# A change to a kernel

A Trainium2 kernel in raw Bass. Each change is traced through the code before it is run; then its result is given, and at the end why.

## The inputs

From the reference program:

~~~python
D_MODEL = 1024
BATCH = 1
SEQ = 2048
DEPTH = 1
DEC_BATCH = 8
DEC_SEQ = 16
PAST_LEN = 512
CHUNK = 64
HEAD_DIM = 64
N_FOX_HEADS = 8
FOX_WIDTH = N_FOX_HEADS * HEAD_DIM
SSM_CH_PER_GROUP = 16
SSM_GROUPS = 16
SSM_WIDTH = SSM_GROUPS * SSM_CH_PER_GROUP
SSM_STATE = 64
N_MEM_HEADS = 4
MEM_WIDTH = N_MEM_HEADS * HEAD_DIM
N_MEM = 256
MIX_WIDTH = FOX_WIDTH + SSM_WIDTH + MEM_WIDTH
Q_BLOCK = 128
EPS = 1e-6
IN_SIZES = (FOX_WIDTH, FOX_WIDTH, FOX_WIDTH, FOX_WIDTH, N_FOX_HEADS, SSM_WIDTH, SSM_WIDTH, MEM_WIDTH, MEM_WIDTH)
IN_COLS = 4 * FOX_WIDTH + N_FOX_HEADS + 2 * SSM_WIDTH + 2 * MEM_WIDTH
kernel_name = "hybrid_fox_s5_memory_stream_step"
~~~

The reference program's inputs, by name, type and shape:

~~~text
x_prompt: float32 [1, 2048, 1024]
x_sample: float32 [8, 16, 1024]
mem_prompt: float32 [1, 256, 1024]
cache_fox_k: float32 [1, 8, 512, 8, 64]
cache_fox_v: float32 [1, 8, 512, 8, 64]
cache_fox_logf: float32 [1, 8, 512, 8]
state_ssm_re: float32 [1, 8, 16, 64]
state_ssm_im: float32 [1, 8, 16, 64]
cache_mem_k: float32 [1, 8, 256, 4, 64]
cache_mem_v: float32 [1, 8, 256, 4, 64]
norm_g: float32 [1, 1024]
w_in: float32 [1, 1024, 3080]
b_forget: float32 [1, 8]
fox_q_norm: float32 [1, 64]
fox_k_norm: float32 [1, 64]
ssm_a_re: float32 [1, 16, 64]
ssm_a_im: float32 [1, 16, 64]
ssm_log_dt: float32 [1, 16]
ssm_b_re: float32 [1, 16, 64, 16]
ssm_b_im: float32 [1, 16, 64, 16]
ssm_c_re: float32 [1, 16, 16, 64]
ssm_c_im: float32 [1, 16, 16, 64]
ssm_d: float32 [1, 16, 16]
w_glu: float32 [1, 256, 256]
b_glu: float32 [1, 256]
mem_norm: float32 [1, 1024]
w_mem_kv: float32 [1, 1024, 512]
mem_q_norm: float32 [1, 64]
mem_k_norm: float32 [1, 64]
w_out: float32 [1, 1024, 1024]
~~~

## The kernel

This version passes the check below. Parts that the changes do not touch are left out, as marked.

~~~python
from contextlib import ExitStack
import numpy as np
import concourse.bass as bass
from concourse import mybir
P = 128
D_MODEL = 1024
KC = D_MODEL // P
SEQ = 2048
DEC_BATCH = 8
DEC_SEQ = 16
TOKENS = SEQ + DEC_BATCH * DEC_SEQ
TILES = TOKENS // P
PROMPT_TILES = SEQ // P
PAST = 512
HD = 64
FOX_HEADS = 8
FOX = FOX_HEADS * HD
GROUPS = 16
CH = 16
SSM = GROUPS * CH
STATE = 64
MEM_HEADS = 4
MEM = MEM_HEADS * HD
N_MEM = 256
# ... lines 25 to 38 left out
AX = mybir.AxisListType
class Place:
    def __init__(self, nc, stack, prefix):
        self.nc, self.stack, self.prefix, self.sems = nc, stack, prefix, []
        stack.callback(self.clear)
# ... lines 44 to 47 left out
    def sb(self, name, shape, dt=F32):
        return self.stack.enter_context(self.nc.sbuf_tensor(f"{self.prefix}_{name}", shape, dt))
    def ps(self, name, shape, dt=F32):
        return self.stack.enter_context(self.nc.psum_tensor(f"{self.prefix}_{name}", shape, dt))
    def sem(self, name):
        self.sems.append(self.nc.alloc_semaphore(name=f"{self.prefix}_{name}"))
        return self.sems[-1]
def fl(ap):
    return ap.bitcast(F32)
# ... lines 57 to 64 left out
MEM_TILE = TILES
PARTS = ((0, 3), (3, 6), (6, 8))
class Room:
    def __init__(self, ap):
        self.ap, self.at = ap, 0
# ... lines 70 to 81 left out
        tiles = [PROMPT_TILES] + list(range(PROMPT_TILES)) if p != "memkv" else [MEM_TILE, MEM_TILE + 1]
# ... lines 83 to 88 left out
def projection_order(items, visits, behind, beside):
    order = [("weights_in", 0), ("x", 0), ("weights", 0, 0), ("weights", 0, 1), ("weights", 0, 2)]
    behind = list(behind)
    n_of = [sum(1 for w in visits[:v] if w[0] == p) for v, (p, _, _) in enumerate(visits)]
    def slot(v):
        if behind and v >= behind[0][0]:
            order.extend(behind.pop(0)[1])
    for v, (p, t, j) in enumerate(visits):
        first = v == 0 or visits[v - 1][0] != p
        last = v + 1 == len(visits) or visits[v + 1][0] != p
        for part in range(3):
# ... lines 100 to 120 left out
    for _, steps in behind:
        order.extend(steps)
    return order
class Slots:
    def __init__(self):
        self.steps = {}
# ... lines 127 to 146 left out
    at = 0
# ... lines 148 to 225 left out
def sample_steps(s, start):
# ... lines 227 to 232 left out
    for b in range(DEC_BATCH):
        at = start + 6 + PERIOD * b
# ... lines 235 to 245 left out
        s.put(at + 11, "smp_probs_read", b)
        s.put(at + 11, "smp_turn_rest", b)
        s.put(at + 12, "smp_rest_read", b)
        s.put(at + 13, "smp_values", b)
# ... lines 250 to 256 stand in the diff
    pass_start = {p: next(v for v, x in enumerate(visits) if x[0] == p) for p in PASSES}
    prep, main = state_steps()
    behind = [(3, s) for s in prep]
    behind += [(pass_start["keys"] + (1 if n < 5 else 2), s) for n, s in enumerate(main)]
# ... lines 261 to 269 left out
    order = projection_order(items, visits, behind, beside)
    def upto(v, passes, each=1):
        return sum(each if isinstance(each, int) else each[p] for p, _, _ in visits[:max(v + 1, 0)] if p in passes)
# ... lines 273 to 301 left out
    NX = sum(1 for p, _, _ in items if p == "state")
    def turned_loads(j):
        return sum(1 for i in range(NX, j + 1) if i % 3 == j % 3)
    def natural(v):
        p, t, _ = visits[v]
# ... lines 307 to 324 left out
        return sum(len(natural_of[w]) for w in range(v + 1) if w % 2 == b)
    def turned_stored_upto(v, b):
        return sum(1 for w in range(v + 1) if w % 2 == b and visits[w][0] in HEADS)
    L = 16
    PAIRS = GROUPS // 2
    NB = SEQ // L
# ... lines 331 to 337 left out
    RE, IM = 0, 1
# ... lines 339 to 343 left out
    KT = PAST // P
    HP, MP = FOX_HEADS // 2, MEM_HEADS // 2
    MROWS = MEM_HEADS * T
    KEYS = PAST + T
    with ExitStack() as stack:
# ... lines 349 to 355 stand in the diff
        xs = a.sb("xs", [P, 3, 2, KC, P], F32R)
        x_turned = a.sb("x_turned", [P, 2, D_MODEL])
        turned = x_turned[:, :, :].rearrange("p u (h t) -> p u h t", t=P)
        work = a.sb("work", [P, D_MODEL])
        sq, qn = work[:, 0:FOX], work[:, FOX:2 * FOX]
        parts = a.sb("parts", [P, 2, FOX_HEADS, 2 * HD])
# ... lines 362 to 367 left out
        bias = a.sb("bias", [P, FOX_HEADS])
# ... lines 369 to 373 left out
        s_const, s_norm, s_gain = a.sem("const"), a.sem("norm"), a.sem("gains")
# ... lines 375 to 383 left out
        s_tr, s_tev = a.sem("turned"), a.sem("turned_read")
# ... lines 385 to 387 left out
        r.at = 17152 + 4352
# ... lines 389 to 397 left out
        scan, before = r.take(2, PAIRS, NBS, at=scan_at), r.take(2, PAIRS, NBS, at=scan_at + 2 * PAIRS * NBS)
# ... lines 399 to 402 left out
        dt, decay, theta, turns, ang, ang2, mag, cos, sin, den, rden, am1, zr, zi, x1, x2 = (
# ... lines 404 to 436 left out
        kc, vc, mk, mv = r.take(KT, FOX), r.take(KT, FOX), r.take(N_MEM // P, MEM), r.take(N_MEM // P, MEM)
# ... lines 438 to 440 left out
        top, negmax, dens, rdens, mneg, mden, mrden = (r.take(2) for _ in range(7))
        probs, mprobs = r.take(KEYS), r.take(N_MEM, rows=MROWS)
        pt, ptn, mpt = r.take(KT, P), r.take(P), r.take(2, MROWS)
# ... lines 444 to 446 left out
        t_ps, s_ps, n_ps = b_ps[0:2], b_ps[2], tr_ps[1][:, :, :].rearrange("p c t -> p (c t)")
# ... lines 448 to 461 left out
        def _(sp):
            for what, *n in order:
# ... lines 464 to 484 left out
                if what == "parameters":
                    with nc.allow_non_contiguous_dma(reason="parameters: a thousand words each"):
# ... lines 487 to 497 left out
                        if n[0] == 2:
                            for k, c in enumerate((I["ssm_c_re"], I["ssm_c_im"])):
                                for twice in range(2):
                                    sp.dma_start(craw[:, k, :, twice, :],
                                                 c[0].rearrange("(i g) p n -> (g p) i n", i=2)).then_inc(s_load, 16)
                        if n[0] == 3:
                            sp.dma_start(skip.rearrange("q g p -> q (g p)"),
                                         I["ssm_d"][0].rearrange("g p -> (g p)").partition_broadcast(CH)).then_inc(s_load, 16)
                            for k, h in enumerate((I["state_ssm_re"], I["state_ssm_im"])):
                                sp.dma_start(hraw[:, k, :], h[0].rearrange("b (g r) n -> (b g) (r n)", r=2)).then_inc(s_load, 16)
                if what == "early_in":
# ... lines 509 to 515 stand in the diff
                    qa, ka, qb, kb = (fl(x[:, :]) for x in K.first_head)
                    dst, src = ((qa[:, :], D.q[0, :, 0:SEQ]), (ka[0:HD, :], D.k[0, 0:HD, 0:SEQ]),
                                (ka[HD:P, :], D.k[0, 0:HD, 0:SEQ]), (qb[0:HD, :], D.q[0, 0:HD, 0:SEQ]),
                                (kb[0:HD, :], D.k[0, HD:P, 0:SEQ]), (kb[ROW_C:ROW_C + 2, :], D.decay[:, 0, :]))[k]
# ... lines 520 to 529 left out
                if what == "turned_in" and n[0] >= NX:
# ... lines 531 to 536 left out
                    first = next(i for i in range(NX) if items[i][1] == t)
# ... lines 538 to 549 left out
                if what == "turn" and visits[n[0]][0] in HEADS:
                    v = n[0]
                    p, t, _ = visits[v]
# ... lines 553 to 664 left out
        def _(pe):
# ... lines 666 to 1455 left out
        def _(pool):
            G = nc.gpsimd
# ... lines 1458 to 1468 left out
            for what, *n in order:
# ... lines 1470 to 1478 left out
                if what == "first" and visits[n[0]][0] in HEADS:
                    v = n[0]
                    p, t, _ = visits[v]
# ... lines 1482 to 1490 left out
                if what == "s5_toep_zero":
                    pool.wait_ge(s_sg, 16)
                    G.memset(toep, 0.0).then_inc(s_zeroed, 1)
                if what == "decay_in":
                    s5_done(pool)
                    G.memset(tri, -1.0).then_inc(s_ones, 1)
                    G.memset(ones, -1.0).then_inc(s_ones, 1)
                    G.memset(sones, 1.0).then_inc(s_ones, 1)
                    pool.wait_ge(s_ones, 3)
                    G.affine_select(out=tri, in_=tri, compare_op=ALU.is_ge, fill=0.0,
                                    base=0, pattern=[[1, P]], channel_multiplier=-1).then_inc(s_ones, 2)
                if what == "early_fill":
# ... lines 1503 to 1513 stand in the diff
                    for x in (vn, dec, qblk, mqblk, ptn):
                        G.memset(x, 0.0).then_inc(s_zero, 1)
                    G.memset(sel, 0.0).then_inc(s_zero, 1)
                    G.memset(rep[:, :, :], 0.0).then_inc(s_zero, 1)
                    pool.wait_ge(s_zero, 7)
                    G.affine_select(out=sel, in_=sel, compare_op=ALU.not_equal, fill=1.0, base=0,
# ... lines 1520 to 1647 stand in the diff
            load(fl(qb[h][0:HD, :]), D.q[head, 0:HD, 0:SEQ])
            load(fl(kb[h][0:HD, :]), D.k[head, HD:P, 0:SEQ])
            load(fl(kb[h][ROW_C:ROW_C + 2, :]), D.decay[:, head, :])
        def load_values(sp, head):
            h, i = head % 2, head // 2
# ... lines 1653 to 1677 stand in the diff
                sp.dma_start(K.w_raw[:, c, :], w_out[c * P:(c + 1) * P, :]).then_inc(K.s_w[c], 16)
            for h in range(FOX_HEADS):
                sp.dma_start(D.fox[SEQ:, h * HD:(h + 1) * HD].rearrange("(b t) d -> b t d", t=DEC_SEQ),
                             D.wide[:, h * DEC_SEQ:(h + 1) * DEC_SEQ, h * HD:(h + 1) * HD]).then_inc(s_gather, 16)
            for h in range(MEM_HEADS):
                sp.dma_start(D.mem[SEQ:, h * HD:(h + 1) * HD].rearrange("(b t) d -> b t d", t=DEC_SEQ),
# ... lines 1684 to 1688 left out
            for head in range(FOX_HEADS - 2, FOX_HEADS):
                store(sp, head)
            sp.wait_ge(s_gather, 16 * (FOX_HEADS + MEM_HEADS))
            for c in range(KC):
                sp.wait_ge(K.s_w[c], 16)
            for h in range(2):
# ... lines 1695 to 1862 stand in the diff
        a = Place(nc, stack, "out")
        w_hi, w_lo = a.sb("w_hi", [P, KC, D_MODEL], F32R), a.sb("w_lo", [P, KC, D_MODEL], F32R)
        s_wh, s_wl = a.sem("w_hi"), a.sem("w_lo")
        x, ssm = a.sb("x", [P, 2, D_MODEL]), a.sb("ssm", [P, 2, KS, P])
        fox, mem = a.sb("fox", [P, 2, 2, FOX]), a.sb("mem", [P, 2, 2, MEM])
# ... lines 1868 to 1872 left out
        s_in, s_store = ([a.sem(f"{k}{i}") for i in range(2)] for k in ("in", "stored"))
# ... lines 1874 to 1876 left out
        LOADS = 5
        block = stack.enter_context(nc.Block())
        PARTS = ((0, 4), (6, 8), (4, 6))
        def tiles(eng, body):
# ... lines 1881 to 1887 left out
        def rows(array, sample, t):
# ... lines 1889 to 1892 left out
        def _(sp):
# ... lines 1894 to 1923 left out
        def _(pool):
# ... lines 1925 to 1931 left out
        def _(pe):
            pe.sem_inc(s_xt, 4)
            def turn(t, u):
# ... lines 1935 to 1957 left out
        def _(act):
            def split(t, u):
# ... lines 1960 to 1976 left out
        def _(dve):
            def split(t, u):
# ... lines 1979 to 2000 left out
    K, D = Names(), Names()
# ... lines 2002 to 2005 left out
        D.q, D.k = scratch("q", (FOX_HEADS, P, TOKENS)), scratch("k", (FOX_HEADS, P, TOKENS))
        D.mq, D.mk = scratch("mq", (MEM_HEADS, P, TOKENS)), scratch("mk", (MEM_HEADS, P, N_MEM))
        D.q_s, D.mq_s = scratch("q_s", (P, FOX)), scratch("mq_s", (P, MEM))
        D.decay, D.decay_s = scratch("decay", (2, FOX_HEADS, SEQ)), scratch("decay_s", (DEC_BATCH, FOX_HEADS, PAST + DEC_SEQ))
        D.fox_gate, D.mem_gate = scratch("fox_gate", (TOKENS, FOX)), scratch("mem_gate", (TOKENS, MEM))
        D.fox, D.mem = scratch("fox", (TOKENS, FOX)), scratch("mem", (TOKENS, MEM))
        D.wide, D.mwide = scratch("wide", (DEC_BATCH, P, FOX)), scratch("mwide", (DEC_BATCH, MEM_HEADS * DEC_SEQ, MEM))
        D.ssm = scratch("ssm", (SSM, TOKENS))
        D.xt, D.sg = scratch("xt", (TILES + 2, P, 2, KC, P)), scratch("sg", (P, 2, 8, TOKENS // 8))
        D.ssm_in, D.ssm_out = scratch("ssm_in", (8, SSM, TOKENS // 8)), scratch("ssm_out", (8, SSM, TOKENS // 8))
        x, xs = I["x_prompt"].rearrange("b s d -> (b s) d"), I["x_sample"].rearrange("b s d -> (b s) d")
        D.x, D.xs = x, xs
        D.y = O["y_prompt"].rearrange("b s d -> (b s) d")
        D.ys = O["y_sample"].rearrange("b s d -> (b s) d")
        D.cache_k = I["cache_fox_k"][0].rearrange("b t h d -> b t (h d)")
        D.cache_v = I["cache_fox_v"][0].rearrange("b t h d -> b t (h d)")
        D.cache_mk = I["cache_mem_k"][0].rearrange("b t h d -> b t (h d)")
        D.cache_mv = I["cache_mem_v"][0].rearrange("b t h d -> b t (h d)")
        D.cache_logf = I["cache_fox_logf"][0]
        D.o_k = O["fox_k_prompt"].rearrange("l b t h d -> (l b t) (h d)")
        D.o_v = O["fox_v_prompt"].rearrange("l b t h d -> (l b t) (h d)")
        D.o_k_s = O["fox_k_sample"].rearrange("l b t h d -> (l b t) (h d)")
        D.o_v_s = O["fox_v_sample"].rearrange("l b t h d -> (l b t) (h d)")
        D.o_logf = O["fox_logf_prompt"].rearrange("l b t h -> (l b t) h")
        D.o_logf_s = O["fox_logf_sample"].rearrange("l b t h -> (l b t) h")
        D.o_mk = O["mem_k_prompt"].rearrange("l b t h d -> (l b t) (h d)")
        D.o_mv = O["mem_v_prompt"].rearrange("l b t h d -> (l b t) (h d)")
        mem = I["mem_prompt"].rearrange("b s d -> (b s) d")
# ... lines 2034 to 2037 left out
        D.rows_of = rows_of
        K.ident, K.identb, K.causal = a.sb("ident", [P, P]), a.sb("identb", [P, P], BF16), a.sb("causal", [P, P], BF16)
        K.neghalf, K.one = a.sb("neghalf", [P, FOX_HEADS]), a.sb("one", [P, 1])
        K.logits = a.sb("logits", [P, TILES * FOX_HEADS])
        K.place = a
        K.s_early, K.s_early_fill = a.sem("early"), a.sem("early_fill")
# ... lines 2044 to 2074 left out
~~~

## The check

Each version is built for the chip and then run in the instruction-level simulator with its race detector on. The run must end, and the outputs must be finite and agree with the reference within bounds. A version can fail by a data race, a semaphore race, a deadlock, NaN or inf, wrong values, a read of memory that it has not written, or a refusal by the build. The simulator fills memory that was never written with NaN and refuses most reads of bytes that still belong to an earlier tile.

## Change 1, to the kernel above

~~~diff
--- before.py
+++ after.py
@@ -250,7 +250,7 @@
         s.put(at + 14, "smp_out", b)
         s.put(at + 15, "smp_values_in", b + 1)
         s.put(at + 15, "smp_store", b)
-ROW_C, ROW_MAX = HD, 96
+ROW_C = HD
 def before_attention(nc, K, D, I, O):
     items, visits = projection_visits()
     NV = len(visits)
@@ -349,7 +349,7 @@
         a = Place(nc, stack, "in")
         with ExitStack() as mixer:
             s5_room = Place(nc, mixer, "s5").sb("room", [P, ROOM])
-        K.first_head = [K.place.sb(k, [n, SEQ], F32R) for k, n in (("qa", P), ("ka", P), ("qb", ROW_MAX + 1), ("kb", ROW_MAX + 1))]
+        K.first_head = [K.place.sb(k, [n, SEQ], F32R) for k, n in (("qa", P), ("ka", P), ("qb", ROW_C + 2), ("kb", ROW_C + 2))]
         late_room = a.sb("late", [P, ROOM - 4 * SEQ])
         wh, wl = a.sb("wh", [P, KC, WIDE], F32R), a.sb("wl", [P, KC, WIDE], F32R)
         raw = a.sb("raw", [P, KC, WIDE])
@@ -509,7 +509,7 @@
                     k = n[0]
                     if k == 0:
                         s5_done(sp)
-                        sp.wait_ge(K.s_early_fill, 4)
+                        sp.wait_ge(K.s_early_fill, 1)
                         for b in range(2):
                             sp.wait_ge(s_tout[b], 16 * turned_stored_upto(pass_start["memkv"] - 1, b))
                         sp.wait_ge(s_decay, 16 * 2)
@@ -1503,11 +1503,7 @@
                     s5_done(pool)
                     pool.wait_ge(s_hr, heads_upto(NV - 1))
                     pool.wait_ge(s_sel, 4)
-                    _, _, qb, kb = (fl(x[:, :]) for x in K.first_head)
-                    G.memset(kb[ROW_C:ROW_MAX, :], 0.0).then_inc(K.s_early_fill, 1)
-                    G.memset(kb[ROW_MAX:ROW_MAX + 1, :], 1.0).then_inc(K.s_early_fill, 1)
-                    G.memset(qb[ROW_C:ROW_MAX, :], 0.0).then_inc(K.s_early_fill, 1)
-                    pool.wait_ge(K.s_early_fill, 3)
+                    qb = fl(K.first_head[2][:, :])
                     G.memset(qb[ROW_C:ROW_C + 2, :], 1.0).then_inc(K.s_early_fill, 1)
                 if what == "smp_fill":
                     s5_done(pool)
@@ -1520,128 +1516,139 @@
                                     pattern=[[-1, FOX_HEADS], [0, T]], channel_multiplier=1).then_inc(s_sel, 2)
                     G.affine_select(out=rep[:, :, :], in_=rep[:, :, :], compare_op=ALU.not_equal, fill=1.0, base=0,
                                     pattern=[[0, FOX_HEADS], [-1, T]], channel_multiplier=1).then_inc(s_sel, 2)
-class Block512:
-    def __init__(self, head, kind, b, out):
-        self.head, self.h, self.kind, self.b, self.out = head, head % 2, kind, b, out
-        fox = kind == "fox"
-        self.key_blocks = 4 * (b + 1) if fox else N_MEM // P
-        self.groups = []
-        for r in range(4):
-            keys = (4 * b + r + 1) * P if fox else N_MEM
-            self.groups += [(r, k0, min(512, keys - k0)) for k0 in range(0, keys, 512)]
-        self.tops = len(self.groups) // 4
-    def first_query(self, k):
-        return max(0, k - 4 * self.b) * P if self.kind == "fox" else 0
-    def diagonal(self, k):
-        return self.kind == "fox" and k >= 4 * self.b
-LEAD = 4
-LAG = 1
-def attention_schedule(blocks, per_head):
-    steps = [(s, k) for s, b in enumerate(blocks) for k in range(b.key_blocks)]
-    start = [steps.index((s, 0)) for s in range(len(blocks))]
-    todo = [(s, n) for s, b in enumerate(blocks) for n in range(len(b.groups))]
-    width = [blocks[s].groups[n][2] for s, n in todo]
-    total = [sum(len(b.groups) for b in blocks[:s + 1]) for s in range(len(blocks))]
-    order, done, rows = [], 0, 0
-    def maximum():
-        nonlocal done
-        s, n = todo[done]
-        order.append(("max", s, n))
-        done += 1
-    def turn_rows():
-        nonlocal rows
-        while rows < len(blocks) and total[rows] <= done:
-            order.append(("row", rows))
-            rows += 1
-    def value(v):
-        order.append(("value",) + steps[v])
-        if v + 1 == len(steps) or steps[v + 1][1] == 0:
-            order.append(("copy", steps[v][0]))
-        if v and steps[v][1] == 0:
-            order.append(("turn", steps[v][0] - 1))
-    while done < total[0]:
-        maximum()
-    turn_rows()
-    for g in range(2):
-        order.append(("keys",) + steps[g])
-    order += [("low",) + steps[0], ("split", 0)]
-    debt = 0
-    for g in range(len(steps)):
-        debt += max((sum(width[done:total[s]]) - debt) / (max(start[s] - LEAD, g) - g + 1)
-                    for s in range(len(blocks))) if done < len(todo) else 0
-        ready = rows < len(blocks) and total[rows] <= done
-        if ready and g + 2 < len(steps) and steps[g + 2][0] == rows and steps[g + 2][1] == 0:
-            turn_rows()
-            ready = False
-        if g + 2 < len(steps):
-            order.append(("keys",) + steps[g + 2])
-        if g + 2 + LEAD in start[per_head::per_head]:
-            order.append(("split", start.index(g + 2 + LEAD)))
-        if ready:
-            turn_rows()
-        must = max([total[s] for s in range(len(blocks)) if start[s] - LEAD <= g], default=0)
-        while done < len(todo) and (done < must or debt >= width[done]):
-            debt = max(0, debt - width[done])
-            maximum()
-        if g - LAG >= 2 and steps[g - LAG - 1][1] == 0:
-            order.append(("norm", steps[g - LAG - 2][0]))
-        if g + 1 < len(steps):
-            order.append(("low",) + steps[g + 1])
-        if g >= LAG:
-            value(g - LAG)
-    for v in range(len(steps) - LAG, len(steps)):
-        value(v)
-    last = len(blocks) - 1
-    return order + [("turn", last), ("norm", last)]
+class Tile:
+    def __init__(self, kind, t):
+        self.kind, self.t = kind, t
+        self.blocks = t + 1 if kind == "fox" else N_MEM // P
+        self.banks = -(-self.blocks // 4)
+        self.lane = t % 2
+class Round:
+    def __init__(self, head, tiles, group):
+        self.head, self.tiles, self.group = head, tiles, group
+        self.banks = []
+        for x in tiles:
+            if x.kind == "fox":
+                self.banks += [[(x, k, min(4, x.blocks - k), 0)] for k in range(0, x.blocks, 4)]
+        mem = [x for x in tiles if x.kind == "mem"]
+        if mem:
+            self.banks.append([(x, 0, x.blocks, x.blocks * i) for i, x in enumerate(mem)])
+        self.blocks = [(x, k0 + j, i, at + j) for i, bank in enumerate(self.banks)
+                       for x, k0, n, at in bank for j in range(n)]
+        self.turns = [self.blocks[i:i + 4] for i in range(0, len(self.blocks), 4)]
+GROUPS_OF_ROUNDS = (
+    (((12,), ()), ((13,), ())), (((14,), ()), ((15,), ())),
+    (((8,), (0, 1)), ((9,), (2, 3))), (((10,), (4, 5)), ((11,), (6, 7))),
+    (((4, 5), ()), ((6, 7), ())), (((0, 1, 2, 3), ()),))
+def attention_rounds():
+    rounds, groups = [], []
+    for head in range(FOX_HEADS):
+        for group in GROUPS_OF_ROUNDS:
+            mine = [Round(head, [Tile("fox", t) for t in fox] + [Tile("mem", t) for t in mem], len(groups))
+                    for fox, mem in group]
+            slot = 0
+            for r in mine:
+                r.slot0 = slot
+                slot += len(r.blocks)
+            groups.append(mine)
+            rounds += mine
+    return rounds, groups
+def attention_order(rounds):
+    last = {n: r.group for n, r in enumerate(rounds) if n + 1 == len(rounds) or rounds[n + 1].group != r.group}
+    order = []
+    def some(what, n, at):
+        if 0 <= n < len(rounds):
+            have = len(rounds[n].turns if what == "turn" else rounds[n].banks)
+            order.extend((what, n, i) for i in at if i < have)
+    for n in range(len(rounds) + 5):
+        some("scores", n, (0,))
+        some("exp", n - 1, (2, 3))
+        some("turn", n - 2, (2, 3))
+        if n - 4 in last:
+            order.append(("back", last[n - 4]))
+        if n - 3 in last:
+            order.append(("values", last[n - 3]))
+        some("scores", n, (1, 2))
+        some("turn", n - 1, (0,))
+        some("scores", n, (3,))
+        some("turn", n - 1, (1,))
+        some("exp", n, (0, 1))
+    return order
 def prompt_attention(nc, K, D, w_out):
     NPAIR = FOX_HEADS // 2
     MQ = SEQ // 2
-    PB = 8
-    PER_HEAD = 6
-    blocks = [Block512(head, kind, b, out) for head in range(FOX_HEADS) for kind, b, out in
-              (("fox", 0, 0), ("fox", 1, 1), ("mem", 0, 4), ("fox", 2, 2), ("mem", 1, 5), ("fox", 3, 3))]
-    order = attention_schedule(blocks, PER_HEAD)
-    BLOCKS = len(blocks)
-    numbers = {e: m for m, e in enumerate(e for e in order if e[0] in ("max", "row"))}
-    step0 = [sum(b.key_blocks for b in blocks[:s]) for s in range(BLOCKS + 1)]
+    RING = 5
+    TURNS = 2
+    LANE = HD + 2
+    rounds, groups = attention_rounds()
+    order = attention_order(rounds)
+    SLOTS = max(sum(len(r.blocks) for r in g) for g in groups)
+    bank0, turn0 = ([sum(len(x(r)) for r in rounds[:n]) for n in range(len(rounds) + 1)]
+                    for x in (lambda r: r.banks, lambda r: r.turns))
+    first_round = [next(n for n, r in enumerate(rounds) if r.head == h) for h in range(FOX_HEADS)] + [len(rounds)]
+    first_group = [rounds[n].group for n in first_round[:-1]] + [len(groups)]
+    group_end = [max(n for n, r in enumerate(rounds) if r.group == d) + 1 for d in range(len(groups))]
+    ready, parts_ready = {}, {}
+    count = partial = 0
+    for n, r in enumerate(rounds):
+        for i, bank in enumerate(r.banks):
+            x, k0, blocks, _ = bank[0]
+            if x.banks > 1:
+                partial += 1
+            if k0 + blocks == x.blocks:
+                count += 1
+            parts_ready[n, i] = partial
+            for j in range(i + 1):
+                if r.banks[j][0][0] is x:
+                    ready[n, j] = count
+    def pairs(d):
+        found = []
+        for r in groups[d]:
+            for s, (x, k, _, _) in enumerate(r.blocks):
+                at = (x.kind, x.t // 2)
+                if at not in [f[0] for f in found]:
+                    found.append((at, {}))
+                dict(found)[at][x.lane, k] = r.slot0 + s
+        return found
+    pairs_of = [pairs(d) for d in range(len(groups))]
+    NP = max(len(p) for p in pairs_of)
+    def pair_at(d, x):
+        return [p[0] for p in pairs_of[d]].index((x.kind, x.t // 2))
     with ExitStack() as stack:
         a = Place(nc, stack, "attn")
         qa, ka, qb, kb = ([x, a.sb(f"{k}1", list(x.shape), F32R)] for k, x in zip(("qa", "ka", "qb", "kb"), K.first_head))
-        v = [a.sb(f"v{h}", [P, PROMPT_TILES, HD + 1]) for h in range(2)]
+        v = [a.sb(f"v{h}", [P, PROMPT_TILES, HD]) for h in range(2)]
         mqa = [a.sb(f"mqa{h}", [P, MQ], F32R) for h in range(2)]
-        mqb = [a.sb(f"mqb{h}", [HD + 1, MQ], F32R) for h in range(2)]
+        mqb = [a.sb(f"mqb{h}", [LANE, MQ], F32R) for h in range(2)]
         mka = [a.sb(f"mka{h}", [P, N_MEM], F32R) for h in range(2)]
-        mkb = [a.sb(f"mkb{h}", [HD + 1, N_MEM], F32R) for h in range(2)]
-        mv = [a.sb(f"mv{h}", [P, N_MEM // P, HD + 1]) for h in range(2)]
-        vh, vl = ([a.sb(f"{k}{h}", [P, PROMPT_TILES, HD + 1], F32R) for h in range(2)] for k in ("vh", "vl"))
-        mvh, mvl = ([a.sb(f"{k}{h}", [P, N_MEM // P, HD + 1], F32R) for h in range(2)] for k in ("mvh", "mvl"))
-        probs = a.sb("probs", [P, PB, 512])
-        probs_h, probs_l = (a.sb(k, [P, PB, 512], F32R) for k in ("probs_h", "probs_l"))
-        tops, negmax = a.sb("tops", [P, 2, 16]), a.sb("negmax", [P, 2, 4])
-        rden = a.sb("rden", [P, 2, 4])
-        out = a.sb("out", [P, 2, PER_HEAD, 4, HD])
-        turned = a.sb("turned", [HD + 1, 512])
-        m_ps = [a.ps(f"sm{i}", [P, 512]) for i in range(2)]
-        k_ps = [a.ps(f"sk{i}", [P, 512]) for i in range(3)]
-        v_ps = [a.ps(f"pv{i}", [HD + 1, 512]) for i in range(2)]
-        o_ps = a.ps("o", [P, 4, HD + 1])
+        mkb = [a.sb(f"mkb{h}", [LANE, N_MEM], F32R) for h in range(2)]
+        mv = [a.sb(f"mv{h}", [P, N_MEM // P, HD]) for h in range(2)]
+        probs = a.sb("probs", [P, 2, 4, 4, P])
+        pt = a.sb("probs_turned", [P, 2, SLOTS, P])
+        tops, negmax = a.sb("tops", [P, 2, 4]), a.sb("negmax", [P, 2, 4])
+        dens, den, rden = a.sb("dens", [P, 2, NP, 2, 4]), a.sb("den", [P, 2, NP, 2]), a.sb("rden", [P, 2, NP, 2])
+        out = a.sb("out", [P, 2, PROMPT_TILES + MQ // P, HD])
+        turned = a.sb("turned", [P, NP, P])
+        s_ps = [a.ps(f"s{i}", [P, 4, P]) for i in range(RING)]
+        t_ps = [a.ps(f"t{i}", [P, 4, P]) for i in range(TURNS)]
+        v_ps = a.ps("pv", [P, NP, P])
         s_fill, s_load = [a.sem(f"fill{h}") for h in range(2)], [a.sem(f"load{h}") for h in range(2)]
-        s_zero = a.sem("zero")
-        s_max, s_top, s_negmax = a.sem("maxscores"), a.sem("top"), a.sem("negmax")
-        s_keys, s_exp, s_value, s_rden, s_norm = (a.sem(k) for k in ("keyscores", "exp", "value", "rden", "norm"))
-        s_vh, s_vl, s_low = a.sem("values_hi"), a.sem("values_lo"), a.sem("low")
-        s_copy, s_back = a.sem("out_copied"), a.sem("out_turned")
+        s_score, s_top, s_neg, s_exp = (a.sem(k) for k in ("scores", "top", "negmax", "exp"))
+        s_turn, s_read_a, s_read_v = (a.sem(k) for k in ("turned", "turned_read_a", "turned_read_v"))
+        s_value, s_copy, s_back, s_den, s_rden, s_norm = (a.sem(k) for k in (
+            "values", "out_copied", "out_turned", "den", "rden", "norm"))
         s_store = [a.sem(f"stored{h}") for h in range(2)]
         s_vload = [a.sem(f"values_loaded{h}") for h in range(2)]
-        LOADS, VLOADS, STORES, FILLS = 6, 7, 2, (3, 6)
+        LOADS, VLOADS, STORES, FILLS = 6, 7, 2, (2, 3)
         s_gather = a.sem("gather")
         block = stack.enter_context(nc.Block())
+        def read_upto(q):
+            return (q + 1) // 2, q // 2
         def load_queries_keys(sp, head):
             h = head % 2
             def load(dst, src):
                 sp.dma_start(dst, src).then_inc(s_load[h], 16)
             if head >= 2:
-                sp.wait_ge(s_keys, step0[(head - 1) * PER_HEAD])
+                sp.wait_ge(s_score, bank0[first_round[head - 1]])
             load(fl(qa[h][:, :]), D.q[head, :, 0:SEQ])
             load(fl(ka[h][0:HD, :]), D.k[head, 0:HD, 0:SEQ])
             load(fl(ka[h][HD:P, :]), D.k[head, 0:HD, 0:SEQ])
@@ -1653,25 +1660,24 @@
             def vload(dst, src):
                 sp.dma_start(dst, src).then_inc(s_vload[h], 16)
             if head >= 2:
-                sp.wait_ge(s_value, step0[(head - 1) * PER_HEAD])
-            vload(v[h][:, :, 0:HD], D.o_v[:, head * HD:(head + 1) * HD].rearrange("(k p) d -> p k d", p=P))
+                sp.wait_ge(s_value, first_group[head - 1])
+            vload(v[h][:, :, :], D.o_v[:, head * HD:(head + 1) * HD].rearrange("(k p) d -> p k d", p=P))
             vload(fl(mqa[h][:, :]), D.mq[i, :, h * MQ:(h + 1) * MQ])
             vload(fl(mqb[h][0:HD, :]), D.mq[i, 0:HD, h * MQ:(h + 1) * MQ])
             vload(fl(mka[h][0:HD, :]), D.mk[i, 0:HD, :])
             vload(fl(mka[h][HD:P, :]), D.mk[i, 0:HD, :])
             vload(fl(mkb[h][0:HD, :]), D.mk[i, HD:P, :])
-            vload(mv[h][:, :, 0:HD], D.o_mv[:, i * HD:(i + 1) * HD].rearrange("(k p) d -> p k d", p=P))
+            vload(mv[h][:, :, :], D.o_mv[:, i * HD:(i + 1) * HD].rearrange("(k p) d -> p k d", p=P))
         def store(sp, head):
             h, i = head % 2, head // 2
-            sp.wait_ge(s_norm, (head + 1) * PER_HEAD)
+            sp.wait_ge(s_norm, first_group[head + 1])
             sp.dma_start(D.fox[0:SEQ, head * HD:(head + 1) * HD].rearrange("(t p) d -> p t d", p=P),
-                         out[:, h, 0:4, :, :].rearrange("p b t d -> p (b t) d")).then_inc(s_store[h], 16)
+                         out[:, h, 0:PROMPT_TILES, :]).then_inc(s_store[h], 16)
             sp.dma_start(D.mem[h * MQ:(h + 1) * MQ, i * HD:(i + 1) * HD].rearrange("(t p) d -> p t d", p=P),
-                         out[:, h, 4:6, :, :].rearrange("p b t d -> p (b t) d")).then_inc(s_store[h], 16)
+                         out[:, h, PROMPT_TILES:, :]).then_inc(s_store[h], 16)
         @block.sync
         def _(sp):
             load_values(sp, 0)
-            sp.wait_ge(s_fill[1], FILLS[1])
             load_queries_keys(sp, 1)
             load_values(sp, 1)
             for c in range(KC):
@@ -1695,168 +1701,161 @@
                 sp.wait_ge(s_store[h], 16 * STORES * NPAIR)
         @block.tensor
         def _(pe):
-            for what, s, *n in order:
-                b = blocks[s]
-                fox, h = b.kind == "fox", b.h
-                q0 = b.b * 512
-                if what == "max":
-                    r, k0, width = b.groups[n[0]]
-                    m = numbers[what, s, n[0]]
-                    bank, q = m_ps[m % 2], slice(q0 + r * P, q0 + (r + 1) * P)
-                    if n[0] == 0 and s == 0:
+            X = nc.tensor
+            for what, s, *rest in order:
+                if what == "scores":
+                    r, i = rounds[s], rest[0]
+                    h, g = r.head % 2, bank0[s] + i
+                    if i == 0 and s == 0:
                         pe.wait_ge(K.s_early, 16 * LOADS)
-                        for k in range(2):
-                            pe.wait_ge(s_fill[k], FILLS[k])
-                    if n[0] == 0 and s % PER_HEAD == 0 and s:
-                        pe.wait_ge(s_load[h], (b.head + 1) // 2 * (16 * LOADS))
-                    if n[0] == 0 and s % PER_HEAD == 2:
-                        pe.wait_ge(s_vload[h], (b.head // 2 + 1) * (16 * VLOADS))
-                    if m >= 2:
-                        pe.wait_ge(s_top, m - 1)
-                    if fox:
-                        nc.tensor.matmul(bank[:, 0:width], qa[h][:, q], ka[h][:, k0:k0 + width], start=True, stop=False)
-                        if k0 + width == q.stop:
-                            nc.tensor.matmul(bank[:, width - P:width], K.identb[:, :], K.causal[:, :],
-                                             start=False, stop=False)
-                        nc.tensor.matmul(bank[:, 0:width], qb[h][0:ROW_C + 2, q], kb[h][0:ROW_C + 2, k0:k0 + width],
-                                         start=False, stop=True).then_inc(s_max, 1)
-                    else:
-                        nc.tensor.matmul(bank[:, 0:width], mqa[h][:, q], mka[h][:, 0:width], start=True, stop=False)
-                        nc.tensor.matmul(bank[:, 0:width], mqb[h][0:HD, q], mkb[h][0:HD, 0:width],
-                                         start=False, stop=True).then_inc(s_max, 1)
-                if what == "row":
-                    m = numbers[what, s]
-                    pe.wait_ge(s_negmax, s + 1)
-                    pe.wait_ge(s_top, m - 1)
-                    for r in range(4):
-                        last = nc.tensor.transpose(m_ps[m % 2][0:1, r * P:(r + 1) * P], negmax[:, s % 2, r:r + 1],
-                                                   K.ident[:, :])
-                    last.then_inc(s_max, 1)
-                if what == "keys":
-                    k, g = n[0], step0[s] + n[0]
-                    at = b.first_query(k)
-                    bank, keys, q = k_ps[g % 3], slice(k * P, (k + 1) * P), slice(q0 + at, q0 + 512)
-                    if k == 0:
-                        pe.wait_ge(s_top, numbers["row", s] + 1)
-                    if g >= 3:
-                        pe.wait_ge(s_exp, 2 * (g - 2))
-                    if fox:
-                        nc.tensor.matmul(bank[:, at:512], ka[h][:, keys], qa[h][:, q], start=True, stop=False)
-                        if b.diagonal(k):
-                            nc.tensor.matmul(bank[:, at:at + P], K.causal[:, :], K.identb[:, :], start=False, stop=False)
-                        nc.tensor.matmul(bank[:, at:512], kb[h][:, keys], qb[h][:, q],
-                                         start=False, stop=True).then_inc(s_keys, 1)
-                    else:
-                        nc.tensor.matmul(bank[:, :], mka[h][:, keys], mqa[h][:, q], start=True, stop=False)
-                        nc.tensor.matmul(bank[:, :], mkb[h][:, keys], mqb[h][:, q],
-                                         start=False, stop=True).then_inc(s_keys, 1)
-                if what == "value":
-                    k, g = n[0], step0[s] + n[0]
-                    pe.wait_ge(s_low, g + 1)
-                    if k == 0 and s % PER_HEAD == 0:
-                        pe.wait_ge(s_vl, 2 * (b.head + 1))
-                    if k == 0 and s >= 2:
-                        pe.wait_ge(s_copy, s - 1)
-                    at = b.first_query(k)
-                    hi_v, lo_v = (vh[h], vl[h]) if fox else (mvh[h], mvl[h])
-                    for j, (vals, part) in enumerate(((hi_v, probs_h), (hi_v, probs_l), (lo_v, probs_h))):
-                        last = nc.tensor.matmul(v_ps[s % 2][:, at:512], vals[:, k, :], part[:, g % PB, at:512],
-                                                start=(k == 0 and j == 0), stop=(k == b.key_blocks - 1 and j == 2))
+                    if i == 0 and s == first_round[r.head] and s:
+                        pe.wait_ge(s_fill[h], FILLS[h])
+                        pe.wait_ge(s_load[h], (r.head + 1) // 2 * (16 * LOADS))
+                    if r.banks[i][0][0].kind == "mem":
+                        pe.wait_ge(s_fill[h], FILLS[h])
+                        pe.wait_ge(s_vload[h], (r.head // 2 + 1) * (16 * VLOADS))
+                    if g >= RING:
+                        pe.wait_ge(s_exp, g - RING + 1)
+                    for x, k0, n, at in r.banks[i]:
+                        bank, q, keys = s_ps[g % RING], slice(x.t * P, (x.t + 1) * P), slice(k0 * P, (k0 + n) * P)
+                        if x.kind == "fox":
+                            X.matmul(bank[:, at:at + n, :], qa[h][:, q], ka[h][:, keys], start=True, stop=False)
+                            if k0 + n == x.blocks:
+                                X.matmul(bank[:, at + n - 1, :], K.identb[:, :], K.causal[:, :], start=False, stop=False)
+                            last = X.matmul(bank[:, at:at + n, :], qb[h][:, q], kb[h][:, keys], start=False, stop=True)
+                        else:
+                            X.matmul(bank[:, at:at + n, :], mqa[h][:, q], mka[h][:, keys], start=True, stop=False)
+                            last = X.matmul(bank[:, at:at + n, :], mqb[h][:, q], mkb[h][:, keys], start=False, stop=True)
+                    last.then_inc(s_score, 1)
+                if what == "turn":
+                    r, q = rounds[s], turn0[s] + rest[0]
+                    mine = r.turns[rest[0]]
+                    pe.wait_ge(s_exp, bank0[s] + max(i for _, _, i, _ in mine) + 1)
+                    if q >= TURNS:
+                        pe.wait_ge(s_read_v if q % 2 else s_read_a, q // 2)
+                    for j, (_, _, i, at) in enumerate(mine):
+                        last = X.transpose(t_ps[q % TURNS][:, j, :], probs[:, s % 2, i, at, :], K.ident[:, :])
+                    last.then_inc(s_turn, 1)
+                if what == "values":
+                    h = groups[s][0].head % 2
+                    by_a, by_v = read_upto(turn0[group_end[s]])
+                    pe.wait_ge(s_read_a, by_a)
+                    pe.wait_ge(s_read_v, by_v)
+                    pe.wait_ge(s_vload[h], (groups[s][0].head // 2 + 1) * (16 * VLOADS))
+                    if s:
+                        pe.wait_ge(s_norm, s)
+                    for j, ((kind, _), slots) in enumerate(pairs_of[s]):
+                        vals = v[h] if kind == "fox" else mv[h]
+                        for k in range(max(k for _, k in slots) + 1):
+                            for lane in range(2):
+                                if (lane, k) in slots:
+                                    last = X.matmul(v_ps[lane * HD:(lane + 1) * HD, j, :], vals[:, k, :],
+                                                    pt[:, s % 2, slots[lane, k], :], start=k == 0,
+                                                    stop=(lane, k + 1) not in slots)
                     last.then_inc(s_value, 1)
-                if what == "turn":
+                if what == "back":
                     pe.wait_ge(s_copy, s + 1)
-                    if s >= 1:
-                        pe.wait_ge(s_norm, s)
-                    for r in range(4):
-                        last = nc.tensor.transpose(o_ps[:, r, :], turned[:, r * P:(r + 1) * P], K.ident[0:HD + 1, 0:HD + 1])
+                    for j in range(len(pairs_of[s])):
+                        last = X.transpose(v_ps[:, j, :], turned[:, j, :], K.ident[:, :])
                     last.then_inc(s_back, 1)
         @block.scalar
         def _(act):
-            for what, s, *n in order:
-                if what == "copy":
-                    act.wait_ge(s_value, step0[s] + blocks[s].key_blocks)
-                    if s >= 1:
+            F = nc.scalar.activation
+            for what, s, *rest in order:
+                if what == "exp":
+                    r, i = rounds[s], rest[0]
+                    g, d = bank0[s] + i, r.group
+                    act.wait_ge(s_neg, ready[s, i])
+                    if s >= 2:
+                        act.wait_ge(s_turn, turn0[s - 1])
+                    if d >= 2:
+                        act.wait_ge(s_norm, d - 1)
+                    for x, k0, n, at in r.banks[i]:
+                        j = pair_at(d, x)
+                        total = den[:, d % 2, j, x.lane:x.lane + 1] if x.banks == 1 else \
+                            dens[:, d % 2, j, x.lane, k0 // 4:k0 // 4 + 1]
+                        top = r.tiles.index(x)
+                        last = F(probs[:, s % 2, i, at:at + n, :], s_ps[g % RING][:, at:at + n, :], ACT.Exp,
+                                 bias=negmax[:, s % 2, top:top + 1], accum_out=total)
+                    last.then_inc(s_exp, 1)
+                if what == "turn" and (turn0[s] + rest[0]) % 2 == 0:
+                    r, q = rounds[s], turn0[s] + rest[0]
+                    n, at = len(r.turns[rest[0]]), r.slot0 + 4 * rest[0]
+                    act.wait_ge(s_turn, q + 1)
+                    if r.group >= 2:
+                        act.wait_ge(s_value, r.group - 1)
+                    F(pt[:, r.group % 2, at:at + n, :], t_ps[q % TURNS][:, 0:n, :], ACT.Copy).then_inc(s_read_a, 1)
+                if what == "values":
+                    act.wait_ge(s_value, s + 1)
+                    if s:
                         act.wait_ge(s_back, s)
-                    nc.scalar.activation(turned[:, :], v_ps[s % 2][:, :], ACT.Copy).then_inc(s_copy, 1)
-                if what == "split":
-                    b = blocks[s]
-                    act.wait_ge(s_vload[b.h], (b.head // 2 + 1) * (16 * VLOADS))
-                    nc.scalar.activation(vh[b.h][:, :, :], v[b.h][:, :, :], ACT.Copy).then_inc(s_vh, 1)
-                    nc.scalar.activation(mvh[b.h][:, :, :], mv[b.h][:, :, :], ACT.Copy).then_inc(s_vh, 1)
-                if what != "keys":
-                    continue
-                g, at = step0[s] + n[0], blocks[s].first_query(n[0])
-                act.wait_ge(s_keys, g + 1)
-                if g >= PB:
-                    act.wait_ge(s_low, g - PB + 1)
-                nc.scalar.activation(probs[:, g % PB, at:512], k_ps[g % 3][:, at:512], ACT.Exp).then_inc(s_exp, 1)
-                if g >= PB:
-                    act.wait_ge(s_value, g - PB + 1)
-                nc.scalar.activation(probs_h[:, g % PB, at:512], k_ps[g % 3][:, at:512], ACT.Exp).then_inc(s_exp, 1)
+                    n = len(pairs_of[s])
+                    F(turned[:, 0:n, :], v_ps[:, 0:n, :], ACT.Copy).then_inc(s_copy, 1)
         @block.gpsimd
         def _(pool):
+            G = nc.gpsimd
+            G.memset(fl(qb[1][ROW_C:ROW_C + 2, :]), 1.0).then_inc(s_fill[1], 1)
             for h in range(2):
-                nc.gpsimd.memset(fl(mkb[h][HD:HD + 1, :]), 1.0).then_inc(s_fill[h], 1)
-            nc.gpsimd.memset(fl(kb[1][ROW_C:ROW_MAX, :]), 0.0).then_inc(s_fill[1], 1)
-            nc.gpsimd.memset(fl(kb[1][ROW_MAX:ROW_MAX + 1, :]), 1.0).then_inc(s_fill[1], 1)
-            for h in range(2):
-                pool.wait_ge(s_fill[h], FILLS[h])
-            for head in range(FOX_HEADS):
-                h = head % 2
-                for j, (x, x_hi, x_lo) in enumerate(((v, vh, vl), (mv, mvh, mvl))):
-                    pool.wait_ge(s_vh, 2 * head + j + 1)
-                    nc.gpsimd.tensor_tensor(x_lo[h][:, :, :], x[h][:, :, :], fl(x_hi[h][:, :, :]),
-                                            ALU.subtract).then_inc(s_vl, 1)
+                G.memset(fl(mqb[h][HD:LANE, :]), 0.0).then_inc(s_fill[h], 1)
+                G.memset(fl(mkb[h][HD:LANE, :]), 0.0).then_inc(s_fill[h], 1)
         @block.vector
         def _(dve):
             V = nc.vector
-            for h in range(2):
-                if h:
-                    V.memset(fl(qb[h][ROW_C:ROW_MAX, :]), 0.0).then_inc(s_zero, 1)
-                    dve.wait_ge(s_zero, 1)
-                    V.memset(fl(qb[h][ROW_C:ROW_C + 2, :]), 1.0).then_inc(s_fill[h], 1)
-                V.memset(v[h][:, :, HD:HD + 1], 1.0).then_inc(s_fill[h], 1)
-                V.memset(mv[h][:, :, HD:HD + 1], 1.0).then_inc(s_fill[h], 1)
-            for what, s, *n in order:
-                b = blocks[s]
-                if what == "max":
-                    r, k0, width = b.groups[n[0]]
-                    m = numbers[what, s, n[0]]
-                    top = tops[:, s % 2, n[0]:n[0] + 1]
-                    if n[0] == 0 and s >= 2:
-                        dve.wait_ge(s_negmax, s - 1)
-                    dve.wait_ge(s_max, m + 1)
-                    V.tensor_reduce(top, m_ps[m % 2][:, 0:width], AX.X, ALU.max).then_inc(s_top, 1)
-                    if n[0] == len(b.groups) - 1:
-                        dve.wait_ge(s_top, m + 1)
-                        if s >= 2:
-                            dve.wait_ge(s_max, numbers["row", s - 2] + 1)
-                        V.tensor_reduce(negmax[:, s % 2, :],
-                                        tops[:, s % 2, 0:4 * b.tops].rearrange("p (r n) -> p r n", n=b.tops),
-                                        AX.X, ALU.max, negate=True).then_inc(s_negmax, 1)
-                if what == "low":
-                    g, at = step0[s] + n[0], b.first_query(n[0])
-                    dve.wait_ge(s_exp, 2 * g + 2)
-                    if g >= PB:
-                        dve.wait_ge(s_value, g - PB + 1)
-                    V.tensor_tensor(probs_l[:, g % PB, at:512], probs[:, g % PB, at:512],
-                                    fl(probs_h[:, g % PB, at:512]), ALU.subtract).then_inc(s_low, 1)
-                if what == "row":
-                    m = numbers[what, s]
-                    dve.wait_ge(s_max, m + 1)
-                    q = slice(b.b * 512, (b.b + 1) * 512)
-                    row = qb[b.h][ROW_MAX:ROW_MAX + 1, q] if b.kind == "fox" else mqb[b.h][HD:HD + 1, q]
-                    V.tensor_copy(row, m_ps[m % 2][0:1, :]).then_inc(s_top, 1)
-                if what == "norm":
+            for what, s, *rest in order:
+                if what == "scores":
+                    r, i = rounds[s], rest[0]
+                    g = bank0[s] + i
+                    x, k0, n, _ = r.banks[i][0]
+                    top = r.tiles.index(x)
+                    bank = s_ps[g % RING]
+                    dve.wait_ge(s_score, g + 1)
+                    if s >= 2:
+                        dve.wait_ge(s_exp, bank0[s - 1])
+                    if x.kind == "mem":
+                        V.tensor_reduce(negmax[:, s % 2, top:top + 2], bank[:, :, :].rearrange("p (x n) k -> p x (n k)", x=2),
+                                        AX.X, ALU.max, negate=True).then_inc(s_neg, 1)
+                    elif x.banks == 1:
+                        V.tensor_reduce(negmax[:, s % 2, top:top + 1], bank[:, 0:n, :].rearrange("p n k -> p (n k)"),
+                                        AX.X, ALU.max, negate=True).then_inc(s_neg, 1)
+                    else:
+                        first = i - k0 // 4
+                        V.tensor_reduce(tops[:, s % 2, i:i + 1], bank[:, 0:n, :].rearrange("p n k -> p (n k)"),
+                                        AX.X, ALU.max).then_inc(s_top, 1)
+                        if k0 + n == x.blocks:
+                            dve.wait_ge(s_top, parts_ready[s, i])
+                            V.tensor_reduce(negmax[:, s % 2, top:top + 1], tops[:, s % 2, first:i + 1],
+                                            AX.X, ALU.max, negate=True).then_inc(s_neg, 1)
+                if what == "turn" and (turn0[s] + rest[0]) % 2 == 1:
+                    r, q = rounds[s], turn0[s] + rest[0]
+                    n, at = len(r.turns[rest[0]]), r.slot0 + 4 * rest[0]
+                    dve.wait_ge(s_turn, q + 1)
+                    if r.group >= 2:
+                        dve.wait_ge(s_value, r.group - 1)
+                    V.tensor_copy(pt[:, r.group % 2, at:at + n, :], t_ps[q % TURNS][:, 0:n, :]).then_inc(s_read_v, 1)
+                if what == "back":
+                    head = groups[s][0].head
+                    h, u, tiles = head % 2, s % 2, [x for r in groups[s] for x in r.tiles]
+                    fox = [x for x in tiles if x.kind == "fox"]
+                    mem = [x for x in tiles if x.kind == "mem"]
+                    nf = len(fox) // 2
+                    dve.wait_ge(s_exp, bank0[group_end[s]])
+                    if fox[0].banks > 1:
+                        V.tensor_reduce(den[:, u, 0:nf, :], dens[:, u, 0:nf, :, 0:fox[0].banks], AX.X, ALU.add)\
+                            .then_inc(s_den, 1)
+                        dve.wait_ge(s_den, sum(1 for g in groups[:s + 1] if g[0].tiles[0].banks > 1))
+                    n = len(tiles) // 2
+                    V.reciprocal(rden[:, u, 0:n, :], den[:, u, 0:n, :]).then_inc(s_rden, 1)
+                    dve.wait_ge(s_rden, s + 1)
                     dve.wait_ge(s_back, s + 1)
-                    if s >= 2:
-                        dve.wait_ge(s_norm, s - 1)
-                    V.reciprocal(rden[:, s % 2, :], o_ps[:, :, HD]).then_inc(s_rden, 1)
-                    dve.wait_ge(s_rden, s + 1)
-                    if s % PER_HEAD == 0 and b.head >= 2:
-                        dve.wait_ge(s_store[b.h], (b.head // 2) * (16 * STORES))
-                    V.tensor_tensor(out[:, b.h, b.out, :, :], o_ps[:, :, 0:HD],
-                                    rden[:, s % 2, :, None].to_broadcast([P, 4, HD]), ALU.mult).then_inc(s_norm, 1)
+                    if s == first_group[head] and head >= 2:
+                        dve.wait_ge(s_store[h], (head // 2) * (16 * STORES))
+                    spans = [(0, nf, fox[0].t)] + ([(nf, n, PROMPT_TILES + mem[0].t)] if mem else [])
+                    for j0, j1, at in spans:
+                        w = 2 * (j1 - j0)
+                        last = V.tensor_tensor(
+                            out[:, h, at:at + w, :], v_ps[:, j0:j1, :].rearrange("p j (l d) -> p (j l) d", l=2),
+                            rden[:, u, j0:j1, :].rearrange("p j l -> p (j l)")[:, :, None].to_broadcast([P, w, HD]), ALU.mult)
+                    last.then_inc(s_norm, 1)
 def output_phase(nc, K, D):
     KF, KS = FOX // P, SSM // P
     with ExitStack() as stack:
~~~

### Trace

1. The diff by hunk.
   - `ROW_MAX` goes. `K.first_head` qb/kb become `[ROW_C + 2 = 66, SEQ]`.
   - `early_in` waits `K.s_early_fill` for 1, not 4. `early_fill` keeps one memset, qb rows 64:66.
   - `Block512` and `attention_schedule` are replaced by `Tile`, `Round`, `GROUPS_OF_ROUNDS`, `attention_rounds` and `attention_order`.
   - New or reshaped buffers include `probs`, `pt`, `dens`, `den` and `turned`, with PSUM `s_ps` x5, `t_ps` x2 and `v_ps`. The semaphore set is new, with `FILLS = (2, 3)`.
   - Loads and stores are gated by `bank0`, `first_group` and `s_norm`, and the sync wait on `s_fill[1]` is dropped.
   - The PE, ACT, Pool and DVE streams are rewritten around scores/exp/turn/values/back.

2. Early fill. Is the new count met? `G.memset(qb[ROW_C:ROW_C + 2, :], 1.0).then_inc(K.s_early_fill, 1)` gives 1, and `sp.wait_ge(K.s_early_fill, 1)` asks for 1. Rows 0:64 of qb and kb, and kb rows 64:66, come from the six early DMAs. Scores read 66 rows, so every row has a writer. PE waits for `K.s_early` 96, which is behind that fill. Closed.

3. Fills for the second buffers. Pool gives `s_fill[0]` two increments (mqb, mkb rows 64:66) and `s_fill[1]` three, equal to `FILLS`. Does the dropped sync wait expose kb[1]? No fill writes kb[1] any more, and qb[1] rows 64:66 are disjoint from the load of rows 0:64. PE waits on both `s_fill[h]` and `s_load[h]` at a new head. Closed.

4. Space. `NP`: group {8, 9, mem 0..3} has pairs fox 4, mem 0 and mem 1, so 3. `v_ps` is 3*128*4 = 1536 bytes, one bank. PSUM is 5+2+1 = 8 banks of 2 KiB. `SLOTS` is 31 (tiles 14 and 15: 15+16), so `pt` is 31744 bytes. The removed vh/vl and two of the three old probs arrays outweigh that, so SBUF shrinks.

5. Shapes of a round. Blocks and banks are: tile 12, 13 blocks in 4 banks; tile 8 with mem 0,1, 3+1 banks; (4,5), 2+2 banks; (0,1,2,3), four banks. So every round has 4 banks and `bank0[n] = 4n`. `probs[P,2,4,4,P]` fits. Turns are 4 per round, except 3 for (4,5) with 11 blocks and 3 for (0..3) with 10.

6. PSUM accumulation. Do two groups in `v_ps` clear each other? The lanes write partitions 0:64 and 64:128, which are different quadrants, and the columns of pair j finish before j+1 starts. The Trainium skill's PSUM page says `first_mm` clears bits and not data, per bank and quadrant, so a finished j keeps its values. The two mem tiles in one score bank also run one after the other. Closed.

7. Bank sharing between engines. An exp waits `s_neg` for `ready[s, i]`, which counts the reduce of the tile's last bank, so ACT does not read a score bank while DVE reads it. `v_ps` goes PE, ACT copy (`s_value`), PE back (`s_copy`), DVE norm (`s_back`), PE values (`s_norm`). `t_ps[0]` is read by ACT at even q and `t_ps[1]` by DVE at odd q; PE asks `q // 2` of the right one. At q=2 that is `s_read_a >= 1`, and at q=3 `s_read_v >= 1`. Closed.

8. Ring trips. Scores (n,0) has g = 4n and waits `s_exp >= 4n - 4`, meaning all of rounds up to n-2. Scores (n,3) waits `4n - 1`, meaning exp (n-1,2). That exp sits earlier in iteration n of `attention_order`. Exp (n,0) waits `turn0[n-1]`, the turns of rounds up to n-2, and those are issued earlier in iteration n. No cycle here.

9. Now the `s_norm` wait in exp. Lines: `d = r.group`, `if d >= 2: act.wait_ge(s_norm, d - 1)`. It asks that groups 0..d-2 be normalised. DVE raises `s_norm` once per `back`. `back` for a group whose last round is m is placed in iteration m+4, and `values` in iteration m+3. Can ACT reach the needed copy before it blocks?

10. Ordinary case: round n starts group d and group d-1 has two rounds. Group d-2 ends at n-3. Its `values` (the ACT copy) is in iteration n, before exp (n,0). Its `back` is in iteration n+1. For DVE and PE to get there they need scores (n+1,0), which waits for the exps of rounds up to n-1, and turns (n-1,2) and (n-1,3), whose exps and preceding reads are all ahead of exp (n,0). First instance: d=2, n=4; group 0 ends at round 1, copied in iteration 4, back in iteration 5. DVE normalises while ACT waits. This works.

11. Head boundary. Groups of head 0 by round are {0,1}, {2,3}, {4,5}, {6,7}, {8,9}, {10}. The sixth group, tiles (0,1,2,3), has a single round. Round 11 is head 1, tile 12, group 6. Exp (11,0) waits `s_norm >= 5`, meaning groups 0..4. Group 4 ends at round 9: `last[9] = 4`. `("values", 4)` is appended when n-3 = 9, iteration 12, and `("back", 4)` when n-4 = 9, iteration 13. Exp (11,0) is appended at the end of iteration 11.

12. The cycle spelled out. ACT holds at exp (11,0) for `s_norm` 5. By then back(3) (last round 7, iteration 11) brings `s_norm` to 4 only. The fifth increment is DVE's `last.then_inc(s_norm, 1)` in back(4), behind `dve.wait_ge(s_back, s + 1)` = 5. PE's back(4) is behind `pe.wait_ge(s_copy, s + 1)` = 5. The fifth `s_copy` comes from ACT's `values` branch, `F(turned[:, 0:n, :], ...).then_inc(s_copy, 1)`, in iteration 12, after the blocked exp in ACT's own stream. The PSUM page calls the ScalarE queue strict FIFO, so the copy cannot pass it.

13. Can anything else supply `s_norm`? Only the `back` branch increments it. Sync only waits on it. The closed loop exp(11,0) → norm(4) → back(4) → copy(4) → exp(11,0) holds on every schedule.

14. Remaining places. `den` for mem tiles is written directly by exp, since their `banks == 1`. `dens` is read over exactly 4, 3 or 2 written parts, equal for both tiles of each pair. DVE waits `s_exp` for the group end before reading them. One builder question stays open: a matmul output `[P, n, P]` against a moving operand `[P, n*P]`. The element counts agree, and the Trainium skill does not say that the shapes must match.

15. Weighing. Races, fills, banks and space close for the traced parts. The certain fault is the ACT wait at the first round of head 1, where a one-round group puts the needed copy one iteration after the wait. The forecast is a hang there, with a build refusal over operand shape as a faint alternative.

Verdict before the run: it deadlocks (chance of passing: 3 in 100).

### Result

The version deadlocked.

~~~text
DeadlockException: Deadlock detected!
simulate(): machine quiescent with 15 timeline(s) still parked — deadlock:
  Core 0: PE waits for ACT, ACT waits for DVE, DVE waits for PE.
  The program has branches, so an instruction said to be still to come may never run.
  Core 0: PE is stuck at I-11324 (Matmult, kernel.py:1722): attn_exp (Sem117) is 44 and must be >= 45. ACT I-15724 (Activation, kernel.py:1778) would add 1, but ACT is stuck at it; 307 more instructions would add to it.
  Core 0: ACT is stuck at I-15724 (Activation, kernel.py:1778): attn_norm (Sem126) is 4 and must be >= 5. DVE I-17839 (TensorTensor, kernel.py:1855) would add 1, but comes 16 instructions after I-17814, where DVE is stuck; 43 more instructions would add to it.
  Core 0: DVE is stuck at I-17814 (EventSemaphore, just before kernel.py:1822): attn_scores (
~~~

## Trying a fix

Steps 11 to 13 found it: ACT's `attn_norm` 4 of 5 is exp (11,0) of group 6; PE's `attn_exp` 44 of 45 is scores (12,1). DVE's cut line names `attn_scores`. A third `den` and `dens` slot moves the wait one group back.

~~~diff
--- before.py
+++ after.py
@@ -1626,5 +1626,5 @@
         pt = a.sb("probs_turned", [P, 2, SLOTS, P])
         tops, negmax = a.sb("tops", [P, 2, 4]), a.sb("negmax", [P, 2, 4])
-        dens, den, rden = a.sb("dens", [P, 2, NP, 2, 4]), a.sb("den", [P, 2, NP, 2]), a.sb("rden", [P, 2, NP, 2])
+        dens, den, rden = a.sb("dens", [P, 3, NP, 2, 4]), a.sb("den", [P, 3, NP, 2]), a.sb("rden", [P, 3, NP, 2])
         out = a.sb("out", [P, 2, PROMPT_TILES + MQ // P, HD])
         turned = a.sb("turned", [P, NP, P])
@@ -1769,10 +1769,10 @@
                     if s >= 2:
                         act.wait_ge(s_turn, turn0[s - 1])
-                    if d >= 2:
-                        act.wait_ge(s_norm, d - 1)
+                    if d >= 3:
+                        act.wait_ge(s_norm, d - 2)
                     for x, k0, n, at in r.banks[i]:
                         j = pair_at(d, x)
-                        total = den[:, d % 2, j, x.lane:x.lane + 1] if x.banks == 1 else \
-                            dens[:, d % 2, j, x.lane, k0 // 4:k0 // 4 + 1]
+                        total = den[:, d % 3, j, x.lane:x.lane + 1] if x.banks == 1 else \
+                            dens[:, d % 3, j, x.lane, k0 // 4:k0 // 4 + 1]
                         top = r.tiles.index(x)
                         last = F(probs[:, s % 2, i, at:at + n, :], s_ps[g % RING][:, at:at + n, :], ACT.Exp,
@@ -1835,5 +1835,5 @@
                 if what == "back":
                     head = groups[s][0].head
-                    h, u, tiles = head % 2, s % 2, [x for r in groups[s] for x in r.tiles]
+                    h, u, tiles = head % 2, s % 3, [x for r in groups[s] for x in r.tiles]
                     fox = [x for x in tiles if x.kind == "fox"]
                     mem = [x for x in tiles if x.kind == "mem"]
~~~

Exp (11,0) now needs group 3, already normalised. Even across a one-round group, group d-3 ends four rounds before group d starts, so its `back` precedes that exp in `order`. Reuse of each slot stays behind `s_norm`. The three arrays grow by 144 bytes per partition together. The other printed waits also point backwards; the remaining risk is an untested later fault, such as a race or wrong values, or something in the left-out sync loop. Chance of passing: 85 in 100.

The patched version passed the check.

The run confirms that one more slot and a wait one group further back end the deadlock and keep the outputs within bounds; the patched version was not run on a chip. The patch cures the fault. It gives up 144 bytes per partition and no part of the change. ACT may now run one group further ahead of the normalising. The third slot of `rden` comes with the shared index `u`; no run tested it alone.

## Why change 1 failed

The rule comes from the code: a wait that guards the reuse of a slot has to name a release that needs nothing, on any engine, that can come only after that wait. The release itself may stand later in `order`: in the ordinary case of step 10 `back` does, and all the ACT work that it needs comes before the wait. Before the change the sums needed no such wait: they came from the column of ones in `v` and `mv`, through the value matmuls into `v_ps` and the transposes into `o_ps`, and no ACT instruction waited for `s_norm`.

A chip would hang too: with the ScalarE order of step 12, the waits are unsatisfiable on every schedule.

The trace in hindsight. The real cause was reached. Steps 11 and 12 decided it and hold. The loop of step 12, through `s_copy`, is real and stands beside the one reported, which runs through `attn_exp`, `attn_norm` and `attn_scores`: PE stops at scores (12,1), before its back(4). The doubt of step 14 about the `[P, n, P]` output against a flat moving operand is settled as far as the build and the simulator go: the patched version passed with the same matmuls.

To carry over. When a pipelined schedule waits on a count of earlier groups to reuse a double buffer, test the wait at the shortest group: follow the awaited release back through every engine and see whether it needs anything that the waiting engine issues only after the wait.
